# A change to a kernel

A Trainium2 kernel in Tile. Each change is traced through the code before it is run; then its result is given, and at the end why.

## The inputs

From the reference program:

~~~python
D_MODEL = 1024
BATCH = 1
SEQ = 1024
DEPTH = 1
DEC_BATCH = 8
DEC_SEQ = 1
PAST_LEN = 256
PAGE_SIZE = 128
N_HEADS = 16
HEAD_DIM = 64
KV_HEADS = 4
Q_PER_KV = N_HEADS // KV_HEADS
ATTN_SCALE = HEAD_DIM ** -0.5
IDX_HEADS = 8
IDX_DIM = 64
IDX_SCALE = IDX_DIM ** -0.5
IDX_W_SCALE = IDX_HEADS ** -0.5
TOPK_MAX = 256
QBLK = 128
D_SGU = D_MODEL
SGU_GROUPS = 8
SGU_CH = D_SGU // SGU_GROUPS
CHUNK = 128
D_FF = 4 * D_MODEL
PLE_DIM = 256
EPS = 1e-6
IN_SPLITS = (N_HEADS * HEAD_DIM, KV_HEADS * HEAD_DIM, KV_HEADS * HEAD_DIM,
             IDX_HEADS * IDX_DIM, IDX_DIM, IDX_HEADS, D_SGU, D_SGU, D_MODEL, D_MODEL)
IN_WIDTH = sum(IN_SPLITS)
kernel_name = "dsa_gmlp_gated_hybrid_step"
_first_inputs = setup_inputs
_narrow_inputs = setup_inputs
~~~

The reference program's inputs, by name, type and shape:

~~~text
x_prompt: float32 [1, 1024, 1024]
x_sample: float32 [8, 1, 1024]
cache_k: float32 [1, 20, 128, 4, 64]
cache_v: float32 [1, 20, 128, 4, 64]
cache_kidx: float32 [1, 20, 128, 64]
page_table: int32 [8, 2]
p_prompt: float32 [1, 1, 1024, 256]
p_sample: float32 [1, 8, 1, 256]
g_mix: float32 [1, 1024]
w_in: float32 [1, 1024, 6216]
g_q: float32 [1, 64]
g_k: float32 [1, 64]
g_sgu: float32 [1, 1024]
w_s: float32 [1, 8, 128, 128]
b_s: float32 [1, 8, 128]
w_o: float32 [1, 1024, 1024]
g_ffn: float32 [1, 1024]
w_up: float32 [1, 1024, 4096]
w_down: float32 [1, 4096, 1024]
g_ple: float32 [1, 1024]
w_pg: float32 [1, 1024, 1024]
w_p: float32 [1, 256, 1024]
~~~

## The kernel

This version passes the check below. Parts that the changes do not touch are left out, as marked.

~~~python
from contextlib import ExitStack
import concourse.bass as bass
import concourse.tile as tile
from concourse import mybir
from concourse._compat import with_exitstack
from concourse.masks import make_identity
F32 = mybir.dt.float32
F32R = mybir.dt.float32r
I32 = mybir.dt.int32
AF = mybir.ActivationFunctionType
ALU = mybir.AluOpType
PSUM = bass.MemoryType.PSUM
DRAM = bass.MemoryType.DRAM
P = 128
D = 1024
S = 1024
NB = 8
T = S + NB
G = T // 3
KC = D // P
NT = S // P
HQ = 16
HKV = 4
HD = 64
HI = 8
PAST = 256
NPG = 2
LD = PAST + 1
# ... lines 29 to 34 stand in the diff
NSLOT = 37
AHEAD = {"q": -800.0, "k": -800.0, "v": -800.0, "ga": -800.0, "vb": -800.0, "u": -1500.0}
GROUP_NS = 3530.0
TAKEN = -3.2e38
FUTURE = -3.0e38
BETWEEN = -3.1e38
HIDE = -1e30
GROUPS = [(0, G), (G, 2 * G), (2 * G, 3 * G)]
LATE = [(TOPK, TOPK + (T - TOPK) // 2), (TOPK + (T - TOPK) // 2, T)]
class Counted:
    def __init__(self, eng, count):
        self._eng, self._count = eng, count
    def __getattr__(self, name):
        fn = getattr(self._eng, name)
        def call(*args, **kw):
            self._count(name, args, kw)
            return fn(*args, **kw)
        return call
@with_exitstack
def step_kernel(ctx, tc, xT, pT, w_in, w_o, w_up, w_down, w_pg, w_p, gv, gqk, wsT, b_s,
                cache_k, cache_v, cache_ki, pages, yT, kT, kiT, v_nat, vn_nat, vnsT):
    nc = tc.nc
    act, pool, sp = nc.scalar, nc.gpsimd, nc.sync
    clock = {"pe": 0.0, "dve": 0.0, "pump": False}
    def columns(ap):
        n = 1
        for d in ap.shape[1:]:
# ... lines 62 to 69 left out
    def count_dve(name, args, kw):
        out = kw.get("in_values") if name == "match_replace" else kw.get("in_") if name == "max" else None
        if out is None:
# ... lines 73 to 77 left out
    cst = ctx.enter_context(tc.tile_pool(name="cst", bufs=1))
    big = ctx.enter_context(tc.tile_pool(name="slots", bufs=1))
    sml = ctx.enter_context(tc.tile_pool(name="small", bufs=1))
    ps = ctx.enter_context(tc.tile_pool(name="ps", bufs=1, space=PSUM))
    drm = ctx.enter_context(tc.tile_pool(name="drm", bufs=1, space=DRAM))
    ctx.enter_context(tc.manual_schedule())
    def slot(name, shape=(P, T), dt=F32):
        return big.tile(list(shape), dt, name=name, tag="s", bufs=NSLOT)
    def part(name):
        return big.tile([P, G], F32, name=name, tag="part", bufs=3)
    def wide(name, dt=F32):
        return big.tile([P, KC, T], dt, name=name, tag="wide", bufs=1)
    def small(name, shape, dt=F32, bufs=1):
        return sml.tile(list(shape), dt, name=name, tag=name, bufs=bufs)
    def bank(name):
        return ps.tile([P, 512], F32, name=name, tag="mm", bufs=4)
    def bank2(name):
        return ps.tile([P, 1024], F32, name=name, tag="big", bufs=2)
    mm = pe.matmul
    deferred = []
    background = []
    def later(n, fn):
        deferred.append([n, fn])
    def pump(ahead):
        clock["pump"] = True
        while background and clock["dve"] < clock["pe"] + GROUP_NS + ahead:
            try:
                if next(background[0]) is None:
                    break
            except StopIteration:
                background.pop(0)
# ... lines 109 to 111 left out
    def drip():
        if tiny:
            tiny.pop(0)()
    def tick(ahead=None):
        for gen in list(paced):
            if next(gen, None) is None:
                paced.remove(gen)
        due = []
        for d in deferred:
            d[0] -= 1
            if d[0] <= 0:
                due.append(d)
        for d in due:
            deferred.remove(d)
            d[1]()
        while tiny:
            drip()
        if ahead is not None:
            pump(ahead)
    def flush():
        while deferred or tiny:
            while tiny:
                drip()
# ... lines 135 to 145 stand in the diff
        if n < len(plan) and n not in raws:
            src, k, _ = plan[n]
            raws[n] = slot("wraw", [P, k, P])
            sp.dma_start(out=raws[n], in_=src)
    def split_weight(n):
        if n < len(plan) and n not in halves:
            load_weight(n)
            _, k, eng = plan[n]
            hi = slot("whi", [P, k, P], F32R)
            lo = slot("wlo", [P, k, P], F32R)
            act.copy(hi, raws[n])
            eng.tensor_tensor(out=lo, in0=raws[n], in1=hi.bitcast(F32), op=ALU.subtract)
            halves[n] = (hi, lo)
    def weight():
# ... lines 160 to 172 stand in the diff
        n = len(A[0])
        for a, b in groups:
            p = bank("acc")
            for k in range(n):
                for w, x in ((hi, A[0]), (hi, A[1]), (lo, A[0])):
# ... lines 178 to 194 stand in the diff
    def split_scaled(src, hi, lo, g):
        act.activation(hi, src, AF.Copy, scale=g)
        dve.scalar_tensor_tensor(out=lo, in0=src, scalar=g, in1=hi.bitcast(F32),
                                 op0=ALU.mult, op1=ALU.subtract)
    QT = T - 3 * 2 * P
    def token_sums(sq, sel, then, make, wait):
        p = make("hst")
        for j in range(4):
            mm(p[32 * j:32 * j + 32, :QT], sel, sq[:, 2 * P * j:2 * P * j + QT], start=True, stop=True)
        st = part("hss")
        act.copy(st[:, :QT], p[:, :QT])
        def turn():
            t = make("hsp")
            for n in range(2):
                pe.transpose(t[:, n * P:(n + 1) * P], st[:, n * P:(n + 1) * P], ident)
            pe.transpose(t[:NB, 2 * P:3 * P], st[:, 2 * P:QT], ident)
            then(t[:, :2 * P].rearrange("p (s j c) -> p j s c", s=2, j=4), t[:NB, 2 * P + 96:3 * P])
        wait(1, turn)
    def by_pairs(a):
        return a.rearrange("p (j s) -> p j s", s=2)
    def inv_rms(sq, n, name, then, make=bank2, wait=later):
        r = small(name, [P, NT + 1])
        pool.memset(r, 1.0)
        def power(prompt, new):
            dve.tensor_scalar(by_pairs(r[:, :NT]), prompt[:, :, :, 0], 1.0 / n, EPS, op0=ALU.mult, op1=ALU.add)
            dve.tensor_scalar(r[:NB, NT:], new[:, 0:1], 1.0 / n, EPS, op0=ALU.mult, op1=ALU.add)
            pool.tensor_tensor(out=r, in0=r, in1=half[:, :NT + 1], op=ALU.pow)
            then(r)
        token_sums(sq, ones, power, make, wait)
    def along_tokens(r, name):
        R = slot(name)
        p = bank2("rb")
        for t in range(NT):
            pe.transpose(p[:, t * P:(t + 1) * P], r[:, t:t + 1].to_broadcast([P, P]), ident)
        q = bank2("rbd")
        pe.transpose(q[:, :NB], r[:NB, NT:NT + 1].to_broadcast([NB, P]), ident[:NB, :NB])
        act.copy(R[:, :S], p)
        act.copy(R[:, S:], q[:, :NB])
        return R
    def across(out, col):
        n = col.shape[0]
        mm(out, col.to_broadcast([n, 64]), ident[:n, :n], start=True, stop=True)
    FIRST, W1_AT, LAG, IN_AT, WARM = 2, 4, 3, 2, 8
    raws[0] = slot("wraw", [P, KC, P])
    x0s = [slot("x0") for _ in range(KC)]
    sp.dma_start(out=raws[0][:, :FIRST], in_=w_in[0][:, :FIRST])
    gvt = cst.tile([P, 4, KC], F32, name="gvt")
    act.dma_start(out=gvt, in_=gv)
    for a, b in GROUPS:
        sp.dma_start(out=x0s[0][:, a:b], in_=xT[0][:, a:b])
    sp.dma_start(out=x0s[1], in_=xT[1])
    sp.dma_start(out=raws[0][:, FIRST:], in_=w_in[0][:, FIRST:])
    for k in range(2, KC):
        if k == W1_AT:
            load_weight(1)
        sp.dma_start(out=x0s[k], in_=xT[k])
    load_weight(2)
    gqkt = cst.tile([P, 2], F32, name="gqkt")
    sp.dma_start(out=gqkt, in_=gqk)
# ... lines 254 to 259 left out
    pair = cst.tile([P, 32], F32, name="pair")
    pool.memset(pair, 0.0)
    pool.memset(pair[0:64, 0:1], 1.0)
    pool.memset(pair[64:128, 1:2], 1.0)
    warm = bank("warm")
    for _ in range(WARM):
        mm(warm[:, :P], ident, ident, start=True, stop=True)
    halves[0] = slot("whi", [P, KC, P], F32R), slot("wlo", [P, KC, P], F32R)
    def split_first(ks):
        hi, lo = halves[0]
        act.copy(hi[:, ks], raws[0][:, ks])
        dve.tensor_tensor(out=lo[:, ks], in0=raws[0][:, ks], in1=hi[:, ks].bitcast(F32), op=ALU.subtract)
    def square_input(k):
        if k % 2:
            act.activation(x0s[k], x0s[k], AF.Square)
# ... lines 275 to 277 left out
    xh, xl = [], []
    for k in range(KC):
        h, l = slot("xh", dt=F32R), slot("xl", dt=F32R)
        for a, b in GROUPS if k == 0 else [(0, T)]:
            split_scaled(x0s[k][:, a:b], h[:, a:b], l[:, a:b], gvt[:, 0, k:k + 1])
        xh.append(h)
        xl.append(l)
        if k == W1_AT - 1:
            split_weight(1)
        if k:
            square_input(k - 1)
        if k == 1:
            split_first(slice(FIRST, KC))
    square_input(KC - 1)
    split_weight(2)
    accsq = x0s[0]
    for k in range(1, KC):
        dve.tensor_tensor(out=accsq, in0=accsq, in1=x0s[k], op=ALU.add)
    X = (xh, xl)
# ... lines 297 to 302 left out
    qis_all = wide("qis", F32R)
# ... lines 304 to 306 left out
    def split_heads(q, a, b, p, then=None):
        for h in range(2):
            o = 64 * h
            act.copy(q[h][o:o + 64, a:b], p[o:o + 64])
        if then:
            then()
        for h in range(2):
            o, x = 64 * h, 64 - 64 * h
            dve.tensor_tensor(out=q[h][x:x + 64, a:b], in0=p[o:o + 64], in1=q[h][o:o + 64, a:b].bitcast(F32),
                              op=ALU.subtract)
    def index_queries(c, a, b, p):
        split_heads(qis[2 * c:2 * c + 2], a, b, p)
        if b == T:
# ... lines 320 to 322 left out
    def input_norm_along():
        norm["R"] = along_tokens(norm["r"], "R_x")
# ... lines 325 to 329 left out
    def index_keys():
        dve.tensor_tensor(out=kis[0:64, :], in0=kraw[0:64, :], in1=norm["R"][0:64, :], op=ALU.mult)
        sp.dma_start(out=kiT, in_=kis[0:64, :])
# ... lines 333 to 335 left out
        act.copy(kih[0:64, :], kis[0:64, :])
        act.copy(kih[64:128, :], kis[0:64, :])
        dve.tensor_tensor(out=kil[0:64, :], in0=kis[0:64, :], in1=kih[0:64, :].bitcast(F32), op=ALU.subtract)
        act.copy(kil[64:128, :], kil[0:64, :].bitcast(F32))
    def index_weights():
        r2w = norm["r2w"]
        p = bank2("wit")
        for t in range(NT):
            pe.transpose(p[:, t * 64:(t + 1) * 64], kraw[64:128, t * P:(t + 1) * P], ident[64:128, 64:128])
        pe.transpose(p[:NB, 512:576], kraw[64:128, S:T], ident[64:128, 64:128])
        dve.tensor_tensor(out=wi[:, :NT, :], in0=p[:, :512].rearrange("p (t c) -> p t c", c=64)[:, :, :HI],
                          in1=r2w[:, :NT].unsqueeze(2).to_broadcast([P, NT, HI]), op=ALU.mult)
        dve.tensor_tensor(out=wi[:NB, NT, :], in0=p[:NB, 512:512 + HI],
                          in1=r2w[:NB, NT:].to_broadcast([NB, HI]), op=ALU.mult)
    at[0] = 2
    qb = bank2("acc2")
    both = dense_in_step(X, [(halves.pop(0), GROUPS, [bank("acc") for _ in GROUPS]),
                             (halves.pop(1), LATE, [qb[:, :512], qb[:, 512:]])], lag=LAG)
    for a, b, p in both[0]:
        act.copy(kraw[:, a:b], p)
    for a, b, p in both[1]:
        index_queries(0, a, b, p)
    later(IN_AT, input_norm)
    for c in range(1, HI // 2):
        for a, b, p in dense(X, LATE):
# ... lines 361 to 363 left out
    r, R, r2 = norm["r"], norm["R"], norm["r2"]
# ... lines 365 to 374 left out
    def score_tiles(tiles):
        behind = None
        n = 0
        for i in tiles:
            L = (i + 1) * P
            mask[i] = m = mask_tile(i)
            for h in range(HI):
                p = bank2("lg")
                for a in range(0, L, 512):
                    b = min(L, a + 512)
                    mm(p[:, a:b], qis[h][:, i * P:(i + 1) * P], kih[:, a:b], start=True, stop=False)
                    mm(p[:, a:b], qis[h][:, i * P:(i + 1) * P], kil[:, a:b], start=False, stop=True)
                rl = slot("rl", [P, L])
                act.activation(rl, p[:, :L], AF.Relu)
                if behind:
                    behind()
                def behind(m=m, rl=rl, h=h, i=i, L=L):
                    if h == 0:
                        dve.tensor_scalar(m, rl, wi[:, i, h:h + 1], None, op0=ALU.mult)
                    else:
                        dve.scalar_tensor_tensor(out=m, in0=rl, scalar=wi[:, i, h:h + 1], in1=m,
                                                 op0=ALU.mult, op1=ALU.add)
                    if h == HI - 1:
                        pool.affine_select(out=m[:, L - P:], in_=m[:, L - P:], pattern=[[-1, P]],
                                           compare_op=ALU.is_ge, fill=FUTURE, base=0, channel_multiplier=1)
                        scored.add(i)
# ... lines 401 to 413 left out
    def take_tiles(tiles):
        while not all(i in scored for i in tiles):
            yield None
        for _ in range(TOPK // 8):
# ... lines 418 to 423 left out
        for i in tiles:
            dve.tensor_scalar(mask[i], mask[i], BETWEEN, HIDE, op0=ALU.is_gt, op1=ALU.mult)
            done.add(i)
        yield 1
    paced.append(score_tiles(range(2, NT)))
# ... lines 429 to 431 left out
    msgu_d = drm.tile([P, NT, T], F32, name="msgu_d")
    sga_d = drm.tile([P, NT, T], F32, name="sga_d")
    q_d = drm.tile([2, P, KC, S], F32, name="q_d")
    ks_d = drm.tile([HKV // 2, 2, P, S], F32, name="ks_d")
    def head_scale(sq, f, then=None):
        def sums():
            pool.memset(f, 1.0)
            token_sums(sq, pair, factor, bank, later)
        def factor(prompt, new):
            dve.tensor_tensor(out=f[:, :NT].rearrange("p (j s) h -> p j s h", s=2), in0=prompt[:, :, :, :2],
                              in1=by_pairs(r2[:, :NT]).unsqueeze(3).to_broadcast([P, NT // 2, 2, 2]), op=ALU.mult)
# ... lines 443 to 445 left out
        def scale():
# ... lines 447 to 457 left out
    for c in range(KC):
        qs, sq = [slot("qs", dt=F32R) for _ in range(2)], slot("sq")
# ... lines 460 to 466 left out
    def key_block(c, kr, sq):
        f = small("fk", [P, NT + 1, 2], bufs=2)
        def spread():
            fx = slot("fx", [P, NT, 2, 64])
            dve.tensor_copy(fx, f[:, :NT].unsqueeze(3).to_broadcast([P, NT, 2, 64]))
            def finish():
                pb, pd = bank2("kb"), bank("kbd")
# ... lines 474 to 483 left out
                ks = slot("ks")
# ... lines 485 to 497 left out
    for c in range(HKV // 2):
        kr, sq = slot("kr"), slot("sq")
# ... lines 500 to 514 left out
        sp.dma_start(out=v_nat[:S, c * P:(c + 1) * P].rearrange("(n p) c -> p n c", p=P), in_=vt)
# ... lines 516 to 529 left out
    def decode():
        pt = small("pt", [P, NB * NPG], I32)
        sp.dma_start(out=pt, in_=bass.AP(tensor=pages.tensor, offset=pages.offset, ap=[[0, P], [1, NB * NPG]]))
# ... lines 533 to 541 left out
        pool.affine_select(out=sel, in_=sel, pattern=[[-HI, NB], [0, HQ]], compare_op=ALU.is_ge, fill=0.0,
                           base=0, channel_multiplier=1)
        pool.affine_select(out=sel, in_=sel, pattern=[[HI, NB], [0, HQ]], compare_op=ALU.is_ge, fill=0.0,
                           base=HI - 1, channel_multiplier=-1)
        own = small("own", [P, NB])
        pool.memset(own, 1.0)
        pool.affine_select(out=own, in_=own, pattern=[[-HQ, NB]], compare_op=ALU.is_ge, fill=0.0,
                           base=0, channel_multiplier=1)
        pool.affine_select(out=own, in_=own, pattern=[[HQ, NB]], compare_op=ALU.is_ge, fill=0.0,
                           base=HQ - 1, channel_multiplier=-1)
        wd = drm.tile([NB, HI], F32, name="wd")
        sp.dma_start(out=wd, in_=wi[:NB, NT, :])
        wc = small("wc", [NB * HI, 1])
        sp.dma_start(out=wc, in_=wd.rearrange("b (h o) -> (b h) o", o=1))
# ... lines 556 to 612 left out
        for kv in range(HKV):
            if kv % 2:
                yield 1
            for h in range(2):
                o = (kv % 2) * 64
                base = zqs[kv // 2][o:o + 64, 0, 4 * kv + h:4 * kv + h + 1]
# ... lines 619 to 697 left out
        for _ in range(4):
# ... lines 699 to 702 left out
        for kv in range(HKV):
            for h in range(2):
                o = (kv % 2) * 64
                base = pp[o:o + 64, (kv // 2) * P + 4 * kv + h:(kv // 2) * P + 4 * kv + h + 1]
                src = bass.AP(tensor=base.tensor, offset=base.offset, ap=[base.ap[0], [2, 2], [2 * P, 2], [32, 4]])
# ... lines 708 to 718 left out
        sp.dma_start(out=sga_d[:, g, :], in_=sg)
    vacc = slot("vacc")
    vba = wide("vb")
    for g in range(NT):
        vb = vba[:, g, :]
        sq = vacc if g == 0 else slot("sq")
# ... lines 725 to 733 left out
    sp.dma_start(out=wst, in_=wsT)
# ... lines 735 to 737 left out
    sp.dma_start(out=bh, in_=bass.AP(tensor=b_s.tensor, offset=b_s.offset, ap=[[0, P], [1, NT * P]]))
    later(4, lambda: act.activation(bh, bh, AF.Copy, scale=0.5))
    w00 = small("w00", [P, NT])
    sp.dma_start(out=w00, in_=bass.AP(tensor=wsT.tensor, offset=wsT.offset, ap=[[0, P], [P, NT]]))
# ... lines 742 to 745 left out
    def value_norm():
        inv_rms(vacc, D, "r_v", lambda r: (rv.__setitem__(0, r), later(1, more)))
        def more():
            pd = bank2("rvd")
# ... lines 750 to 761 left out
        sp.dma_start(out=vn_nat[:, g * P:(g + 1) * P].rearrange("(n p) c -> p n c", p=P), in_=vn)
# ... lines 763 to 788 left out
    def sgu_u(g):
        us[g] = u = slot("u")
        for a, b, p in dense(X):
            dve.tensor_tensor(out=u[:, a:b], in0=p, in1=R[:, a:b], op=ALU.mult)
            act.activation(u[:, a:b], u[:, a:b], AF.Gelu_apprx_tanh)
            tick(AHEAD["u"])
    def sgu_gate(g, groups=GROUPS, W=None):
        u, mx = us.pop(g), mixed.pop(g)
        for a, b, p in dense(X, groups, W):
            sg = part("sg")
            dve.tensor_tensor(out=sg, in0=p, in1=R[:, a:b], op=ALU.mult)
            act.activation(sg, sg, AF.Tanh, scale=0.5)
            dve.scalar_tensor_tensor(out=mx[:, a:b], in0=sg, scalar=1.0, in1=mx[:, a:b],
                                     op0=ALU.add, op1=ALU.mult)
            tick(AHEAD["u"])
        if groups is GROUPS:
            later(2, lambda: gate_out(g, u, mx))
        return u, mx
    def gate_out(g, u, mx):
        pool.tensor_tensor(out=u, in0=u, in1=mx, op=ALU.mult)
        sp.dma_start(out=msgu_d[:, g, :], in_=u)
# ... lines 810 to 821 left out
    W_last = weight()
    u_last, mx_last = sgu_gate(NT - 1, GROUPS[:NG], W_last)
    while paced:
        tick()
    sp.dma_start(out=vnsT, in_=vnd)
    flush()
    m = wide("m")
    m01 = slot("m01", [P, 2 * P])
    pool.memset(m01, 0.0)
    pool.affine_select(out=m01[:, P:], in_=m01[:, P:], pattern=[[-1, P]], compare_op=ALU.is_ge, fill=HIDE,
                       base=0, channel_multiplier=1)
    mask[1], mask[0] = m01, m01[:, P:]
    engines = {"PE": pe, "ACT": act, "DVE": dve, "Pool": pool, "SP": sp}
    ops = []
    class Op:
        def __init__(self, eng, ns, fn, deps=(), prio=0.0, lag=0.0):
            self.eng = (eng,) if isinstance(eng, str) else eng
            self.ns = ns if isinstance(ns, tuple) else (ns,)
            self.fn, self.prio, self.lag = fn, prio, lag
            self.deps = [d for d in deps if d is not None]
            self.end = None
            self.on = None
            ops.append(self)
        def start(self, n, free):
            t = free[self.eng[n]]
            for d in self.deps:
                t = max(t, d.end + d.lag + (LAT if d.on != self.eng[n] else 0.0 if d.on == "PE" else LAT2))
            return t
    def emit():
        free = dict.fromkeys(engines, 0.0)
        todo = list(ops)
        while todo:
            ready = []
            for o in todo:
                if any(d.end is None for d in o.deps):
                    continue
                e, t, n = min((o.start(n, free) + o.ns[n], o.start(n, free), n) for n in range(len(o.eng)))
                ready.append((t, o.prio, len(ready), o, e, n))
            first = min(r[0] for r in ready)
            best = min((r for r in ready if r[0] <= first + SLACK), key=lambda r: (r[1], r[0]) if SLACK else r[:2])
            t, _, _, o, e, n = best
            o.end, o.on = e, o.eng[n]
            free[o.on] = e
            o.fn(engines[o.on])
            todo.remove(o)
        return max(free.values())
    prev = None
    for a, b in GROUPS[NG:]:
        rest = {}
        def project(eng, k, a, b, rest):
            if k == 0:
                rest["p"] = bank("acc")
            hi, lo = W_last
            for w, x in ((hi, X[0]), (hi, X[1]), (lo, X[0])):
                mm(rest["p"][:, :b - a], w[:, k, :], x[k][:, a:b], start=(k == 0 and w is hi and x is X[0]),
                   stop=(k == KC - 1 and w is lo))
        def scaled(eng, a, b, rest):
            rest["sg"] = part("sg")
            eng.tensor_tensor(out=rest["sg"], in0=rest["p"][:, :b - a], in1=R[:, a:b], op=ALU.mult)
        def gate(eng, rest):
            eng.activation(rest["sg"], rest["sg"], AF.Tanh, scale=0.5)
        def times(eng, a, b, rest):
            eng.scalar_tensor_tensor(out=mx_last[:, a:b], in0=rest["sg"], scalar=1.0, in1=mx_last[:, a:b],
                                     op0=ALU.add, op1=ALU.mult)
        for k in range(KC):
            prev = Op("PE", 441.0, lambda e, k=k, a=a, b=b, rest=rest: project(e, k, a, b, rest), [prev], FILL)
# ... lines 888 to 892 left out
    for c in range(1, HKV):
        keys_ready[c] = Op("SP", 240.0, lambda e, c=c: load_keys(c), [keys_ready[c - 1]], prio=2 * c - 3.5, lag=6000.0)
    taken = {}
    prev = None
    for tiles in pairs:
        rounds = [i for i in tiles if i not in done]
        if rounds:
            gen = takers[tiles]
            for _ in range(left(tiles)):
# ... lines 902 to 909 left out
    def query_ops(i, deps, prio):
        q_ops[i] = [Op("SP", 120.0, lambda e: load_queries(i), deps, prio, lag=3000.0 if deps else 6000.0)]
    def unit_ops(n, i, c):
# ... lines 913 to 924 left out
        ld = Op("SP", 120.0, load, [back3, gated_out if c == HKV - 1 else None], prio, lag=3000.0)
        def scores(eng, hs):
            room = bank2("sc")
            for n, h in enumerate(hs):
                p = env["sc", h] = room[:, 512 * n:] if n else room
                lhs = qsts[i][h % 2][:, 2 * c + h // 2, :]
                for a in range(0, L, 512):
                    b = min(L, a + 512)
                    mm(p[:, a:b], lhs, khd[c][:, a:b], start=True, stop=False)
                    mm(p[:, a:b], lhs, kld[c][:, a:b], start=False, stop=True)
        def masked(eng, h):
# ... lines 936 to 940 left out
            env["p"].append(s)
            eng.tensor_tensor_reduce(out=s, in0=env["sc", h][:, :L], in1=mask[i], scale=1.0, scalar=FUTURE,
                                     op0=ALU.add, op1=ALU.max, accum_out=env["mx"][:, h:h + 1])
# ... lines 944 to 947 left out
        def exponential(eng, h):
            s = env["p"][h]
            sc = s_q[:, 2 * c + h // 2, i, h % 2:h % 2 + 1]
            eng.activation(s, s, AF.Exp, bias=env["mx"][:, 4 + h:5 + h], scale=sc, accum_out=env["sum"][:, h:h + 1])
        exps = []
        some = 2 if L <= 512 else 1
        for h0 in range(0, 4, some):
# ... lines 955 to 958 left out
            s_ops.append(so)
            for h in hs:
                mo = Op("DVE", 1.06 * L + 60, lambda e, h=h: masked(e, h), [so, back3, taken.get(i)], prio)
                bo = Op("DVE", 75.0, lambda e, h=h: bias(e, h), [mo], prio)
                exps.append(Op("ACT", 1.06 * L + 240, lambda e, h=h: exponential(e, h), [bo], prio))
            s_used.append(mo)
        def inverse(eng):
# ... lines 966 to 968 left out
            eng.tensor_copy(env["rx"], rc.unsqueeze(2).to_broadcast([P, 4, 64]))
        iv = Op("DVE", 430.0, inverse, exps + [back2], prio + 0.2)
        def along(eng):
            env["po"] = bank("po")
# ... lines 973 to 981 left out
        def turn(eng, j):
            env["pp", j] = pp = bank("pp")
            for h in range(4):
                eng.transpose(pp[:, h * P:(h + 1) * P], env["p"][h][:, j * P:(j + 1) * P], ident)
        def keep(eng, j):
            env["pt", j] = pt = big.tile([P, 2, 2, P], F32, name="pt", tag="pt", bufs=3)
            src = env["pp", j].rearrange("p (a b t) -> p a b t", a=2, b=2)
            if eng is act:
                eng.copy(pt, src)
            else:
                eng.tensor_copy(pt, src)
        def values(eng, j):
            pt = env["pt", j]
            for h in range(2):
                mm(env["po"][h * 64:(h + 1) * 64, :256], vts[c // 2][:, j, (c % 2) * HD:(c % 2 + 1) * HD],
                   pt[:, :, h, :], start=(j == 0), stop=(j == i))
        for j in range(i + 1):
            to = Op("PE", 430.0, lambda e, j=j: turn(e, j),
                    exps + [t_ops[-1] if t_ops else None, t_used[-2] if len(t_used) >= 2 else None], prio + T_LAST)
            t_ops.append(to)
            ko = Op(("ACT", "DVE"), (500.0, 620.0), lambda e, j=j: keep(e, j),
                    [to, pv_ops[-3] if len(pv_ops) >= 3 else None], prio - 0.5)
            t_used.append(ko)
            pv_ops.append(Op("PE", 460.0, lambda e, j=j: values(e, j),
                             [ko, gt, pv_ops[-1] if pv_ops else None], prio))
        lasts.append(t_ops[-1])
# ... lines 1008 to 1010 left out
        def add(eng):
            eng.tensor_tensor(out=m[:, 2 * c:2 * c + 2, cols], in0=env["g2"], in1=env["ms"], op=ALU.add)
        mg = Op("DVE", 340.0, merge, [pv_ops[-1]], prio - 0.5)
        ends.append(Op("Pool", 700.0, add, [mg], prio))
    for n, (i, c) in enumerate(units):
        if i not in q_ops:
            query_ops(i, [lasts[n - 4]] if n >= 4 else [], n - 8.0)
        unit_ops(n, i, c)
    def new_rows(eng):
        ga, ms = small("gad", [P, KC, NB]), small("msd", [P, KC, NB])
        sp.dma_start(out=ga, in_=sga_d[:, :, S:])
        sp.dma_start(out=ms, in_=msgu_d[:, :, S:])
        eng.tensor_tensor(out=od, in0=od, in1=ga, op=ALU.mult)
        eng.tensor_tensor(out=m[:, :, S:], in0=od, in1=ms, op=ALU.add)
    new = Op("Pool", 500.0, new_rows, [lasts[2], gated_out], 2.0)
    Op("SP", 60.0, lambda e: load_weight(at[0]), [lasts[-8]], 0.0)
    mh, ml = [None] * KC, [None] * KC
    def m_hi(eng, k):
        mh[k] = slot("mh", dt=F32R)
        eng.copy(mh[k], m[:, k, :])
    def m_lo(eng, k):
        ml[k] = slot("ml", dt=F32R)
        eng.tensor_tensor(out=ml[k], in0=m[:, k, :], in1=mh[k].bitcast(F32), op=ALU.subtract)
    sw = Op("ACT", 950.0, lambda e: split_weight(at[0]), [lasts[-5]], len(units) - 5.0, lag=1000.0)
    for k in range(KC):
        done_ = [e for e, (i, c) in zip(ends, units) if c == k // 2] + [new]
# ... lines 1037 to 1065 stand in the diff
            if k == 3:
                inv_rms(self.acc, D, "r_" + self.name, self.keep, wait=lambda n, fn: setattr(self, "turn", fn))
            if k == 4:
                self.turn()
# ... lines 1070 to 1079 stand in the diff
    for k in (6, 7):
# ... lines 1081 to 1133 stand in the diff
            sp.dma_start(out=yT[k], in_=z)
def kernel(x_prompt, x_sample, cache_k, cache_v, cache_kidx, page_table, p_prompt, p_sample, g_mix, w_in,
           g_q, g_k, g_sgu, w_s, b_s, w_o, g_ffn, w_up, w_down, g_ple, w_pg, w_p):
    import numpy as np
    import concourse.bacc as bacc
    from concourse.bass_utils import run_bass_kernel_spmd
    def lay(a):
        return np.ascontiguousarray(np.asarray(a))
    def chunks(w):
        k, m = w.shape
        return lay(w.reshape(k // P, P, m // P, P).transpose(2, 1, 0, 3))
    def feature_major(a, b):
        a = np.concatenate([np.asarray(a).reshape(S, -1), np.asarray(b).reshape(NB, -1)], 0)
        return lay(a.T.reshape(-1, P, T))
    wi_ = np.asarray(w_in)[0]
    edges = np.cumsum([0, 1024, 256, 256, 512, 64, 8, 1024, 1024, 1024, 1024])
    wq, wk, wv, wqi, wki, wwi, wu, wvb, wga, wgb = [wi_[:, a:b] for a, b in zip(edges[:-1], edges[1:])]
    first = np.concatenate([wki, wwi, np.zeros((D, P - HD - HI), wi_.dtype)], 1)
    ugb = [wu[:, :P]]
# ... lines 1153 to 1159 stand in the diff
        "pT": feature_major(p_prompt, p_sample),
# ... lines 1161 to 1167 stand in the diff
        "gqk": lay(np.stack([np.tile(np.asarray(g)[0], 2) for g in (g_q, g_k)], 1)),
        "wsT": lay(np.asarray(w_s)[0].transpose(2, 0, 1)),
        "b_s": lay(np.asarray(b_s)[0]),
        "cache_k": lay(np.asarray(cache_k)[0].reshape(-1, HKV * HD)),
        "cache_v": lay(np.asarray(cache_v)[0].reshape(-1, HKV * HD)),
        "cache_ki": lay(np.asarray(cache_kidx)[0].reshape(-1, HD)),
        "pages": lay(np.asarray(page_table).reshape(1, -1)),
    }
    outs = {
        "yT": (KC, P, T), "kT": (2, P, T), "kiT": (HD, T), "v_nat": (T, HKV * HD), "vn_nat": (S, D),
        "vnsT": (P, NT, NB),
    }
    nc = bacc.Bacc("TRN2", target_bir_lowering=False, num_devices=1)
    args = {n: nc.dram_tensor(n, a.shape, mybir.dt.from_np(a.dtype), kind="ExternalInput").ap()
            for n, a in ins.items()}
    args.update({n: nc.dram_tensor(n, s, F32, kind="ExternalOutput").ap() for n, s in outs.items()})
    with tile.TileContext(nc) as tc:
        step_kernel(tc, **args)
    res = run_bass_kernel_spmd(nc, [ins], core_ids=[0]).results[0]
    def token_major(a):
        return np.asarray(a).reshape(-1, T).T
    y, k, ki, v = token_major(res["yT"]), token_major(res["kT"]), token_major(res["kiT"]), np.asarray(res["v_nat"])
    vn = np.asarray(res["vn_nat"])
    vns = np.asarray(res["vnsT"]).transpose(2, 1, 0)
    return tuple(lay(a) for a in (
        y[:S].reshape(1, S, D), y[S:].reshape(NB, 1, D),
        k[:S].reshape(1, 1, S, HKV, HD), v[:S].reshape(1, 1, S, HKV, HD), ki[:S].reshape(1, 1, S, HD),
        vn.reshape(1, 1, S, D),
        k[S:].reshape(1, NB, 1, HKV, HD), v[S:].reshape(1, NB, 1, HKV, HD), ki[S:].reshape(1, NB, 1, HD),
        vns.reshape(1, NB, 1, D)))
~~~

## The check

Each version is built for the chip and then run in the instruction-level simulator with its race detector on. The run must end, and the outputs must be finite and agree with the reference within bounds. A version can fail by a data race, a semaphore race, a deadlock, NaN or inf, wrong values, a read of memory that it has not written, or a refusal by the build. The simulator fills memory that was never written with NaN and refuses most reads of bytes that still belong to an earlier tile. Tile gives a tile its slot at its first write; tiles of one tag take their slots in the order in which the code first writes them, while other ready work may be reordered; a deadlock over slots is found when the kernel is built.

## Change 1, to the kernel above

~~~diff
--- before.py
+++ after.py
@@ -29,6 +29,9 @@
 TOPK = 256
 TOPK_D = 64
 FFB = 8
+TH = T // 2
+TQ = T // 4
+DOWN = [FFB - 1] + list(range(FFB - 1))
 EPS = 1e-6
 NG, FILL = 2, 3.0
 LAT, LAT2, SLACK, S_FIRST, T_LAST = 180.0, 60.0, 0.0, 1.5, 0.1
@@ -135,11 +138,10 @@
             tick()
     plan = [(w_in[c], KC, pool if c > 1 else dve) for c in range(w_in.shape[0])]
     plan += [(w_o[c], KC, dve) for c in range(KC)]
-    for f in range(FFB):
-        plan += [(w_up[4 * f + c], KC, dve) for c in range(4)]
-        plan += [(w_down[f, c], 8, dve) for c in range(4)]
-    for c in range(KC):
-        plan += [(w_p[c], 2, dve), (w_pg[c], KC, dve)]
+    plan += [(w_up[4 * f + c], KC, dve) for f in range(FFB) for c in (0, 2, 1, 3)]
+    at_pg = len(plan)
+    plan += [(w_pg[c], KC, dve) for c in range(KC)]
+    pauses = (w_in.shape[0], at_pg)
     raws, halves = {}, {}
     at = [0]
     def load_weight(n):
@@ -160,13 +162,10 @@
         n = at[0]
         at[0] += 1
         split_weight(n)
-        if n + 1 != w_in.shape[0]:
+        if n + 1 not in pauses:
             split_weight(n + 1)
-        if not n + 1 <= w_in.shape[0] <= n + 2:
-            load_weight(n + 2)
-        if n + 1 < len(plan) and plan[n + 1][1] < KC:
-            split_weight(n + 2)
-            load_weight(n + 3)
+            if n + 2 not in pauses:
+                load_weight(n + 2)
         return halves.pop(n)
     def dense(A, groups=GROUPS, W=None, base=0):
         hi, lo = W or weight()
@@ -178,17 +177,18 @@
                     mm(p[:, :b - a], w[:, base + k, :], x[k][:, a:b],
                        start=(k == 0 and w is hi and x is A[0]), stop=(k == n - 1 and w is lo))
             yield a, b, p[:, :b - a]
-    def dense_in_step(A, jobs, hook=None, lag=0):
+    def dense_in_step(A, jobs, hook=None, lag=0, ks=range(KC)):
         n = len(A[0])
         for step in range(n + lag * (len(jobs) - 1)):
             for j, ((hi, lo), groups, outs) in enumerate(jobs):
-                k = step - lag * j
-                if not 0 <= k < n:
+                at_ = step - lag * j
+                if not 0 <= at_ < n:
                     continue
+                k = ks[at_]
                 for w, x in ((hi, A[0]), (hi, A[1]), (lo, A[0])):
                     for (a, b), p in zip(groups, outs):
                         mm(p[:, :b - a], w[:, k, :], x[k][:, a:b],
-                           start=(k == 0 and w is hi and x is A[0]), stop=(k == n - 1 and w is lo))
+                           start=(at_ == 0 and w is hi and x is A[0]), stop=(at_ == n - 1 and w is lo))
             if hook:
                 hook(step)
         return [[(a, b, p[:, :b - a]) for (a, b), p in zip(groups, outs)] for _, groups, outs in jobs]
@@ -1037,29 +1037,32 @@
         hi = Op("ACT", 960.0, lambda e, k=k: m_hi(e, k), done_ + [sw], len(units) - 4.0 + k // 2 + 1.5)
         Op("DVE", 1150.0, lambda e, k=k: m_lo(e, k), [hi], len(units) - 4.0 + k // 2 + 1.5)
     emit()
+    x1_d = drm.tile([P, KC, T], F32, name="x1_d")
     W0 = weight()
     x1a = wide("x1")
     x1 = [x1a[:, k, :] for k in range(KC)]
     for k in range(KC):
         sp.dma_start(out=x1[k], in_=xT[k])
-    def in_step(A, hook=None, W=None):
-        return dense_in_step(A, [(W or weight(), GROUPS, [bank("acc") for _ in GROUPS])], hook)[0]
+    def in_step(A, hook=None, W=None, ks=range(KC)):
+        return dense_in_step(A, [(W or weight(), GROUPS, [bank("acc") for _ in GROUPS])], hook, ks=ks)[0]
     class Norm:
-        def __init__(self, gi, name):
-            self.gi, self.name = gi, name
+        def __init__(self, gi, name, x):
+            self.gi, self.name, self.x = gi, name, x
             self.hi, self.lo = [None] * KC, [None] * KC
             self.acc = slot("acc")
+            self.n = 0
         def square(self, k):
-            if k == 0:
-                act.activation(self.acc, x1[k], AF.Square)
+            self.n += 1
+            if self.n == 1:
+                act.activation(self.acc, self.x[k], AF.Square)
             else:
                 sq = slot("sq")
-                act.activation(sq, x1[k], AF.Square)
-                eng = dve if k == KC - 1 else pool
+                act.activation(sq, self.x[k], AF.Square)
+                eng = dve if self.n == KC else pool
                 eng.tensor_tensor(out=self.acc, in0=self.acc, in1=sq, op=ALU.add)
         def split(self, k):
             self.hi[k], self.lo[k] = slot("nh", dt=F32R), slot("nl", dt=F32R)
-            split_scaled(x1[k], self.hi[k], self.lo[k], gvt[:, self.gi, k:k + 1])
+            split_scaled(self.x[k], self.hi[k], self.lo[k], gvt[:, self.gi, k:k + 1])
         def keep(self, r):
             self.r = r
         def hook(self, k):
@@ -1070,10 +1073,11 @@
             if k == KC - 1:
                 self.R = along_tokens(self.r, "R_" + self.name)
     M = (mh, ml)
-    n1 = Norm(2, "1")
+    n1 = Norm(2, "1", x1)
     for k in range(KC):
         for a, b, p in (dense(M) if k else in_step(M, W=W0)):
             dve.tensor_tensor(out=x1[k][:, a:b], in0=p, in1=x1[k][:, a:b], op=ALU.add)
+        sp.dma_start(out=x1_d[:, k, :], in_=x1[k])
         if k < 6:
             n1.square(k)
             n1.split(k)
@@ -1081,53 +1085,237 @@
         n1.split(k)
         n1.square(k)
     X1 = (n1.hi, n1.lo)
-    ph, pl = [], []
+    h_d = drm.tile([FFB - 1, 7, 2, P, 2, TH], F32, name="h_d")
+    e_d = drm.tile([P, KC, T], F32, name="e_d")
+    hw = wide("hw")
+    own_ops = {}
+    pieces = []
+    def operands(f, j, row):
+        b11, b12 = hw[:, row, :TH], hw[:, row, TH:]
+        b21, b22 = hw[:, row + 1, :TH], hw[:, row + 1, TH:]
+        t1, t2 = hw[:, row + 2, :TH], hw[:, row + 2, TH:]
+        t3, t4 = hw[:, row + 3, :TH], hw[:, row + 3, TH:]
+        def less(out, x, y):
+            return lambda: dve.tensor_tensor(out=out, in0=x, in1=y, op=ALU.subtract)
+        def keep(i, src):
+            def piece():
+                op = slot("hop", [P, 2, TH], F32R)
+                act.copy(op[:, 0], src)
+                dve.tensor_tensor(out=op[:, 1], in0=src, in1=op[:, 0].bitcast(F32), op=ALU.subtract)
+                if f == DOWN[0]:
+                    own_ops[i, j] = op
+                else:
+                    sp.dma_start(out=h_d[f, i, :, :, j, :].rearrange("h p t -> p h t"), in_=op.bitcast(F32))
+            return piece
+        return [keep(0, b11), less(t1, b12, b11), keep(1, t1), keep(2, b21), keep(3, b22), less(t3, b22, b12),
+                keep(4, t3), less(t2, b22, t1), keep(5, t2), less(t4, b21, t2), keep(6, t4)]
+    for f in range(FFB):
+        for j in range(2):
+            row = 4 * j
+            for q, c in enumerate((j, j + 2)):
+                h = hw[:, row + q, :]
+                for a, b, p in (dense(X1) if f + j + q else in_step(X1, n1.hook)):
+                    z = part("z")
+                    act.activation(z, p, AF.Relu)
+                    pool.tensor_tensor(out=h[:, a:b], in0=z, in1=z, op=ALU.mult)
+                    for _ in range(2):
+                        if pieces:
+                            pieces.pop(0)()
+            while pieces:
+                pieces.pop(0)()
+            pieces = operands(f, j, row)
+    R2 = n1.R
+    pool.tensor_tensor(out=R2, in0=R2, in1=R2, op=ALU.mult)
+    def embed(g, between=None):
+        ph, pl = [], []
+        for k in range(2):
+            e = slot("pe")
+            sp.dma_start(out=e, in_=pT[k])
+            h, l = slot("ph", dt=F32R), slot("pl", dt=F32R)
+            act.copy(h, e)
+            dve.tensor_tensor(out=l, in0=e, in1=h.bitcast(F32), op=ALU.subtract)
+            ph.append(h)
+            pl.append(l)
+        raw = slot("pwraw", [P, 4, 2, P])
+        hi, lo = slot("pwhi", [P, 4, 2, P], F32R), slot("pwlo", [P, 4, 2, P], F32R)
+        sp.dma_start(out=raw, in_=w_p[4 * g:4 * g + 4].rearrange("c p k m -> p c k m"))
+        act.copy(hi, raw)
+        dve.tensor_tensor(out=lo, in0=raw, in1=hi.bitcast(F32), op=ALU.subtract)
+        def project():
+            for n in range(4):
+                e = slot("e")
+                for a, b, p in dense((ph, pl), W=(hi[:, n], lo[:, n])):
+                    act.activation(e[:, a:b], p, AF.Copy, scale=0.5)
+                sp.dma_start(out=e_d[:, 4 * g + n, :], in_=e)
+        return project
+    steps = [(f, o) for f in DOWN for o in range(4)]
+    draw, dhalf, ds = {}, {}, {}
+    def down_load(n):
+        if n < len(steps):
+            f, o = steps[n]
+            draw[n] = slot("draw", [P, 4, 2, P])
+            sp.dma_start(out=draw[n], in_=w_down[f, o])
+    def down_sums(n):
+        if n < len(steps):
+            w = draw[n]
+            a11, a12, a22, a21 = (w[:, q] for q in range(4))
+            ds[n] = s_ = slot("ds", [P, 4, 2, P])
+            pool.tensor_tensor(out=s_[:, 0], in0=a21, in1=a22, op=ALU.add)
+            pool.tensor_tensor(out=s_[:, 1], in0=s_[:, 0], in1=a11, op=ALU.subtract)
+            pool.tensor_tensor(out=s_[:, 2], in0=a11, in1=a21, op=ALU.subtract)
+            pool.tensor_tensor(out=s_[:, 3], in0=a12, in1=s_[:, 1], op=ALU.subtract)
+    def down_hi(n, part_):
+        if n < len(steps):
+            src = ds[n] if part_ else draw[n][:, :3]
+            k = 4 if part_ else 3
+            hi = slot("dhi", [P, k, 2, P], F32R)
+            act.copy(hi, src)
+            dhalf[n, part_] = [hi, None]
+    def down_lo(n, part_):
+        if n < len(steps):
+            src = ds.pop(n) if part_ else draw[n][:, :3]
+            k = 4 if part_ else 3
+            hi = dhalf[n, part_][0]
+            lo = slot("dlo", [P, k, 2, P], F32R)
+            dve.tensor_tensor(out=lo, in0=src, in1=hi.bitcast(F32), op=ALU.subtract)
+            dhalf[n, part_][1] = lo
+    ops = {DOWN[0]: own_ops}
+    def load_op(f, i):
+        if f is None:
+            return
+        hl = [slot("hop", [P, 2, TH], F32R) for _ in range(2)]
+        for h in range(2):
+            sp.dma_start(out=hl[h].bitcast(F32), in_=h_d[f, i, h])
+        d = ops.setdefault(f, {})
+        for j in range(2):
+            d[i, j] = (hl[0][:, j], hl[1][:, j])
+    def right(f, i, j):
+        op = ops[f][i, j]
+        return op if isinstance(op, tuple) else (op[:, 0], op[:, 1])
+    class Pair:
+        def __init__(self, name, one):
+            self.one = one
+            if one:
+                t = bank2(name)
+                self.at = [t[:, 512 * s:512 * s + TQ] for s in range(2)]
+                self.all = t.rearrange("p (s c) -> p s c", s=2)[:, :, :TQ]
+            else:
+                self.at = [bank(name)[:, :TQ] for _ in range(2)]
+        def to(self, out, first):
+            views = [(out.rearrange("p (s c) -> p s c", s=2), self.all)] if self.one else \
+                [(out[:, TQ * s:TQ * s + TQ], self.at[s]) for s in range(2)]
+            for o, p in views:
+                if first:
+                    act.copy(o, p)
+                else:
+                    dve.tensor_tensor(out=o, in0=p, in1=o, op=ALU.add)
+    def product(n, f, i, w, pair, start):
+        hi, lo = dhalf[n, w[0]]
+        hi, lo = hi[:, w[1]], lo[:, w[1]]
+        for j in range(2):
+            xh, xl = right(f, i, j)
+            for l, x in ((hi, xh), (hi, xl), (lo, xh)):
+                for s in range(2):
+                    mm(pair.at[s], l[:, j, :], x[:, TQ * s:TQ * s + TQ],
+                       start=(start and j == 0 and l is hi and x is xh),
+                       stop=(j == 1 and l is lo), skip_group_check=not start)
+    A11, A12, A22 = (0, 0), (0, 1), (0, 2)
+    S1, S2, S3, S4 = (1, 0), (1, 1), (1, 2), (1, 3)
+    down_load(0)
+    down_load(1)
+    first_embed = embed(0)
+    down_sums(0)
+    for part_ in range(2):
+        down_hi(0, part_)
+        down_lo(0, part_)
+    first_embed()
+    while pieces:
+        pieces.pop(0)()
+    acc = wide("acc")
+    u2s = [slot("u2", [P, 2, TH]) for _ in range(2)]
     n2 = None
-    for f in range(FFB):
-        hh, hl = [], []
-        for c in range(4):
-            h, l = slot("hh", dt=F32R), slot("hl", dt=F32R)
-            hh.append(h)
-            hl.append(l)
-            for a, b, p in (dense(X1) if f + c else in_step(X1, n1.hook)):
-                z = part("z")
-                dve.tensor_tensor(out=z, in0=p, in1=n1.R[:, a:b], op=ALU.mult)
-                dve.scalar_tensor_tensor(out=z, in0=z, scalar=0.0, in1=z, op0=ALU.max, op1=ALU.mult)
-                act.copy(h[:, a:b], z)
-                pool.tensor_tensor(out=l[:, a:b], in0=z, in1=h[:, a:b].bitcast(F32), op=ALU.subtract)
-        last = f == FFB - 1
+    for n, (f, o) in enumerate(steps):
+        down_load(n + 2)
+        first, last = f == DOWN[0], f == DOWN[-1]
+        follows = None if last else DOWN[DOWN.index(f) + 1]
+        c11, d12 = acc[:, 2 * o, :TH], acc[:, 2 * o, TH:]
+        c21, c22 = acc[:, 2 * o + 1, :TH], acc[:, 2 * o + 1, TH:]
+        u2 = u2s[o // 2][:, o % 2]
+        if o == 1:
+            for i in range(2):
+                load_op(follows, i)
+        if last and o == 0:
+            n2 = Norm(3, "2", [acc[:, 2 * (k % 4) + k // 4, :] for k in range(KC)])
+            last_embed = embed(1)
         if last:
-            n2 = Norm(3, "2")
-            for k in range(2):
-                e = slot("pe")
-                sp.dma_start(out=e, in_=pT[k])
-                h, l = slot("ph", dt=F32R), slot("pl", dt=F32R)
-                act.copy(h, e)
-                dve.tensor_tensor(out=l, in0=e, in1=h.bitcast(F32), op=ALU.subtract)
-                ph.append(h)
-                pl.append(l)
-        for o in range(4):
-            W = weight()
-            for oo in range(2):
-                k = 2 * o + oo
-                for a, b, p in dense((hh, hl), W=W, base=4 * oo):
-                    dve.tensor_tensor(out=x1[k][:, a:b], in0=p, in1=x1[k][:, a:b], op=ALU.add)
-                if last:
-                    n2.split(k)
-                    n2.square(k)
+            xr = [slot("xr") for _ in range(2)]
+            for h in range(2):
+                sp.dma_start(out=xr[h], in_=x1_d[:, o + 4 * h, :])
+        def free(i):
+            if o == 3 and i > 1:
+                load_op(follows, i)
+        a = Pair("pa", True)
+        product(n, f, 0, A11, a, True)
+        a.to(u2, first)
+        d = Pair("pd", True)
+        product(n, f, 1, S1, d, True)
+        d.to(c22, first)
+        down_sums(n + 1)
+        down_hi(n + 1, 0)
+        product(n, f, 2, A12, a, False)
+        a.to(c11, first)
+        free(2)
+        product(n, f, 3, S4, d, False)
+        d.to(d12, first)
+        free(3)
+        down_lo(n + 1, 0)
+        down_hi(n + 1, 1)
+        c = Pair("pc", False)
+        product(n, f, 4, S3, c, True)
+        c.to(c22, False)
+        free(4)
+        b = Pair("pb", False)
+        product(n, f, 5, S2, b, True)
+        b.to(u2, False)
+        free(5)
+        down_lo(n + 1, 1)
+        product(n, f, 6, A22, c, False)
+        c.to(c21, first)
+        free(6)
+        dhalf.pop((n, 0))
+        dhalf.pop((n, 1))
+        draw.pop(n)
+        if o == 3:
+            ops.pop(f)
+        if last:
+            dve.tensor_tensor(out=d12, in0=d12, in1=u2, op=ALU.add)
+            both = acc[:, 2 * o + 1, :].rearrange("p (s c) -> p s c", s=2)
+            dve.tensor_tensor(out=both, in0=both, in1=u2.unsqueeze(1).to_broadcast([P, 2, TH]), op=ALU.add)
+            for h in range(2):
+                k = o + 4 * h
+                x = n2.x[k]
+                dve.tensor_tensor(out=x, in0=x, in1=R2, op=ALU.mult)
+                (pool if o < 3 else dve).tensor_tensor(out=x, in0=x, in1=xr[h], op=ALU.add)
+                n2.split(k)
+                n2.square(k)
+            if o == 2:
+                load_weight(at_pg)
+                load_weight(at_pg + 1)
+    split_weight(at_pg)
+    last_embed()
     X2 = (n2.hi, n2.lo)
+    x2 = n2.x
     for k in range(KC):
         e = slot("e")
-        for a, b, p in dense((ph, pl)):
-            act.activation(e[:, a:b], p, AF.Copy, scale=0.5)
+        sp.dma_start(out=e, in_=e_d[:, k, :])
         z = slot("y")
-        for a, b, p in (dense(X2) if k else in_step(X2, n2.hook)):
+        for a, b, p in (dense(X2) if k else in_step(X2, n2.hook, ks=[0, 4, 1, 5, 2, 6, 3, 7])):
             dve.tensor_tensor(out=z[:, a:b], in0=p, in1=n2.R[:, a:b], op=ALU.mult)
             act.activation(z[:, a:b], z[:, a:b], AF.Tanh, scale=0.5)
             dve.scalar_tensor_tensor(out=z[:, a:b], in0=z[:, a:b], scalar=1.0, in1=e[:, a:b],
                                      op0=ALU.add, op1=ALU.mult)
             eng = dve if k == KC - 1 else pool
-            eng.tensor_tensor(out=z[:, a:b], in0=z[:, a:b], in1=x1[k][:, a:b], op=ALU.add)
+            eng.tensor_tensor(out=z[:, a:b], in0=z[:, a:b], in1=x2[k][:, a:b], op=ALU.add)
             if k == KC - 1:
                 sp.dma_start(out=yT[k][:, a:b], in_=z[:, a:b])
         if k < KC - 1:
@@ -1153,7 +1341,8 @@
     for g in range(NT):
         ugb += [wu[:, (g + 1) * P:(g + 2) * P]] * (g + 1 < NT) + [wgb[:, g * P:(g + 1) * P]]
     w_in_t = chunks(np.concatenate([first, wqi, wq, wk, wv, wga, wvb] + ugb, 1))
-    wd = np.asarray(w_down)[0].reshape(FFB, 4, P, 4, 2, P).transpose(0, 3, 2, 4, 1, 5)
+    wd = np.asarray(w_down)[0].reshape(FFB, 2, 2, P, 2, 4, P).transpose(0, 5, 3, 4, 1, 2, 6)
+    wd = np.stack([wd[:, :, :, a, b] for a, b in ((0, 0), (0, 1), (1, 1), (1, 0))], 3)
     gvec = np.stack([np.asarray(g)[0].reshape(KC, P) for g in (g_mix, g_sgu, g_ffn, g_ple)], 0)
     ins = {
         "xT": feature_major(x_prompt, x_sample),
@@ -1161,7 +1350,7 @@
         "w_in": w_in_t,
         "w_o": chunks(np.asarray(w_o)[0]),
         "w_up": chunks(np.asarray(w_up)[0]),
-        "w_down": lay(wd.reshape(FFB, 4, P, 8, P)),
+        "w_down": lay(wd),
         "w_pg": chunks(np.asarray(w_pg)[0]),
         "w_p": chunks(np.asarray(w_p)[0]),
         "gv": lay(gvec.transpose(2, 0, 1)),
~~~

### Trace

1. Diff, hunk by hunk.
   - Constants: `TH` = 516, `TQ` = 258, `DOWN` = [7,0..6]. `NSLOT = 37` stays.
   - Plan: w_up in order 0,2,1,3; w_down and w_p leave; `at_pg`, `pauses`.
   - `weight`: pause rule. `dense_in_step`: contraction order `ks`.
   - `x1_d` in DRAM; `Norm` takes its tensor list.
   - FFN: `h_d`, `e_d`, wides `hw` and `acc`, tag "s" tiles `hop`, `draw`, `ds`, `dhi`, `dlo`, `u2`, `xr`, `pw*`. PSUM pairs a, d (tag "big") and b, c (tag "mm").
   - Tail: e from `e_d`, x from `n2.x`. Host: w_down relaid.

2. Is the seven-product scheme right? `down_sums` gives S1=A21+A22, S2=S1-A11, S3=A11-A21, S4=A12-S2. `operands` gives T1=B12-B11, T3=B22-B12, T2=B22-T1, T4=B21-T2. Pair a holds P1, then P1+A12·B21 = C11. Pair d holds S1·T1, then adds S4·B22. Pair c holds S3·T3, then adds A22·T4. `u2` is P1+S2·T2. The last adds put u2 into d12, c21 and c22. This is Winograd's form, with the sign of T4 matched.

3. Is the weight layout matched? The reshape is (f, half b, j, p, half a, o, m), transposed to f,o,p,a,b,j,m, and stacked as 11,12,22,21. `a11, a12, a22, a21` unpacks that order. For f, j=0 the chunks are 0 and 2, and for j=1 they are 1 and 3, which is the plan's order. Output k = o+4h lies at `acc` row 2o+h, which `2 * (k % 4) + k // 4` reproduces.

4. Moving R out of the relu: R is positive, so relu(pR)² = relu(p)²R². R2 is squared once, after all X1 uses, and is applied to x once before `xr` is added. Correct.

5. Are the restarted PSUM groups sound? a is started at product 0, read, then extended with start False by product 2. The Trainium skill's PSUM page states that the written-bits stay set until the next `first_mm` in that bank and quadrant. Each half of a pair has its own bank, so one start does not clear the other. Hardware allows a synchronised read of a partial sum in mid-group, and Tile orders same-bank pairs. "big" holds a and d; "mm" holds c and b, two banks each.

6. Do the wides overlap in need? `x1` ends with n1 and the `x1_d` stores, before `hw`. `hw` ends when `while pieces` drains, before `acc` is first written. f=7 is kept in `own_ops`; the others go to `h_d[0..6]`. Each reload reads bytes stored under the same f, i, h and j.

7. Does `weight` ever miss a split? Its last w_up call stops at `at_pg`. `load_weight(at_pg)`, `load_weight(at_pg + 1)` and `split_weight(at_pg)` come before the tail. Closed by those lines.

8. Slots of tag "s" (37, each 4128 bytes) early in the down phase. At n=1: own 14, loads of the next f 4, u2 2, R2 1, draws 2, halves of this step 4. That makes 27; with the next step's ds and halves it peaks at about 31. At o=3 each `free(i)` loads two tiles after product i has used its two. That fits.

9. Same count for the last f (n=28..31). Before n=28: ops 14, u2 2, R2 1, halves 4, draw29 1 = 22. `down_load(30)` makes 23. `last_embed = embed(1)` keeps ph, pl, pwhi, pwlo = 6 tiles until after the loop: 29. `xr` 31, `ds` 32, then dhi and dlo peak near 35. At the end: two nh/nl pairs 4, acc 1, halves 4, draw30 1, so 33.

10. n=29: draw31 34, xr 36, ds 37, and dhi(30,0) would be the 38th. Is this a stop? PE does not need that dhi. Products 2 to 5 of n=29 can run ahead: a and d are evacuated by DVE before its `down_lo`, and c and b have free banks. Product 5 is the last use of the part-1 halves and frees two. Then dhi and dlo of (30,0) enter, draw30 goes, and dhi(30,1) makes 37. `c.to(c22, False)` precedes dlo(30,1) on DVE, so product 6 can run and free two more. This step scrapes through.

11. n=30, start: ops 14, embed 6, R2 1, u2s[1] 1, halves(30) 4, draw31 1, nh/nl 8, acc 1 = 36. The two `xr` make 38 and `ds` 39. PE running ahead through product 5 frees the two part-1 halves, leaving 37 with ds in place. Next is `down_hi(n + 1, 0)`, a 38th tile, on ACT.

12. What could free a slot then? The ops are needed again at o=3. The embed tiles wait for `last_embed()`. nh/nl and acc wait for the tail. draw31 needs `down_lo(31,0)`, which needs this dhi. ds needs dhi(31,1), later in tag order. The part-0 halves of 30 need product 6, which extends pair c and so needs `c.to(c22, False)` to have read it. On DVE that add is written after `down_lo(n + 1, 0)`, which reads the missing dhi. xr is read only in the epilogue, also later on DVE. With DVE in written order, this is a closed cycle: dhi, slot, product 6, c.to, down_lo, dhi.

13. Could the builder move `c.to(c22)` ahead of down_lo? It is ready work, and if reordered it would free two slots and the chain could go on. The kernel enters `tc.manual_schedule()` and its own `emit` lays out engine order by hand, which points to written order per engine. The body of that mode is not printed. This is the uncertain link.

14. Remaining places. The tail `ks` has first trip `at_ == 0` and last `at_ == n - 1`, so start and stop are right. `e_d` and `x1_d` are written whole before being read. `ops` is rebound to a dict only after `emit`. No operand is illegal: Pool touches only SBUF and PSUM is read by ACT and DVE.

15. Weighing: arithmetic, layouts, PSUM and DRAM reads close. The fault met first is slot exhaustion at n=30, where 38 tiles are wanted of 37 and every release lies behind the waiting write in engine order. The forecast is a slot deadlock found at build. The doubt is whether DVE work may be reordered past `down_lo`.

Verdict before the run: it deadlocks (chance of passing: 38 in 100).

### Result

The version deadlocked.

~~~text
DeadlockException: Deadlock detected!
Tile dhi_17498 (needed by I-17499, InstTensorCopy from kernel.py::1172) is waiting for a slot of tag 's' of pool 'slots' (bufs=37); all of that tag's slots are held by R_1_10304, acc_17168, dhi_17361, dlo_17389, draw_17322, ds_17493, hop_16795, hop_16796, hop_16799, hop_16800, hop_17081, hop_17082, hop_17098, hop_17099, hop_17122, hop_17123, hop_17142, hop_17143, hop_17162, hop_17163, nh_17308, nh_17315, nh_17445, nh_17454, nl_17309, nl_17316, nl_17446, nl_17455, ph_17171, ph_17177, pl_17172, pl_17178, pwhi_17182, pwlo_17183, u2_13749, xr_17461, xr_17462.
If the tiles on a line above must be live at the same time, raise bufs= for their tag or give some of them another tag.
  line 1373, in kernel: with tile.TileContext(nc) as tc:
~~~

## Trying a fix

Steps 11 and 12 found it: waiting dhi_17498 is `down_hi(31, 0)`; its 37 holders include ds_17493, xr_17461, xr_17462 and six embed tiles, ph_17171 to pwlo_17183. Those six must retire before n=30; with them kept, even that step's end totals 41.

~~~diff
--- before.py
+++ after.py
@@ -1299,9 +1299,10 @@
                 n2.split(k)
                 n2.square(k)
+            if o == 0:
+                last_embed()
             if o == 2:
                 load_weight(at_pg)
                 load_weight(at_pg + 1)
     split_weight(at_pg)
-    last_embed()
     X2 = (n2.hi, n2.lo)
     x2 = n2.x
~~~

Projecting at the end of n=28 adds up to four short-lived e tiles to 33, so 37, and each leaves with its store. Afterwards six more slots are free: n=29 peaks near 34, n=30 near 36 without early releases, and its end with two wraw tiles holds 35. The last xr pair makes 37, then products release hop tiles. The margin there is thin, and numerical or race faults of the unbuilt tail may still be hidden. Chance of passing: 77 in 100.

The patched version passed the check.

The run confirms that projecting the second embedding at the end of n=28 cures the slot deadlock; the patched version was not run on a chip. "must retire before n=30" is too strong: splitting `x2` later would also free slots. The forecast's counts were not reported, so as to the slots the pass shows only that the tiles fit. The patch gives up `last_embed()` as PE work between the loop and the tail. No other place needs mending.

## Why change 1 failed

The deciding rule is the check's own: with `NSLOT = 37`, a tile takes its slot at its first write, in code order within the tag, so a 38th waits for a release. That each release lies behind the waiting write, a copy on ACT, by way of DVE's written order is likely, as the message names only the holders. Before the change the down projection had no `hop`, `draw`, `ds` or `xr` tiles, and took its halves from `weight()`.

On a chip. The build stops while the instructions are being ordered, so no program exists and nothing reaches a chip.

The trace in hindsight. Steps 11 and 12 decided it; their 36 at the start of n=30, 39 with `xr` and `ds`, and 37 after product 5 agree with the message's holders, part-1 halves absent and one `u2` left. Two details were false, and neither changes the forecast. Step 12 puts the read of `xr` on DVE, but at n=30 o is 2, so `(pool if o < 3 else dve)` puts it on Pool; it still lies behind the missing tile, because it takes `x` after DVE's product with `R2` in the epilogue. Step 8 counts two `u2` at n=1, but `u2s[1]` is first written at n=2, so its count is one too high. Step 13, on whether DVE might take `c.to(c22)` before `down_lo`, rested on the unprinted body of `manual_schedule`. The result fits written order; the message does not state the rule. Step 10's tight passage of n=29 is borne out, as the build stopped one step later. The patched version no longer depends on such a passage, since the six embed tiles are gone by n=29.

To carry over. When a change keeps prefetched or early-split tiles in a shared tag across a software-pipelined loop, count the live tiles of each trip, the last ones included, and check whether each release lies behind the waiting write in an engine's written order.
